# A change to a kernel

A Trainium2 kernel in raw Bass. Each change is traced through the code before it is run; then its result is given, and at the end why.

## The inputs

From the reference program:

~~~python
D_MODEL = 1024
BATCH = 1
SEQ = 256
DEPTH = 2
HEAD_DIM = 64
ROPE_THETA = 500000.0
ROT_DIM = HEAD_DIM // 4
GRID_W = 64
EPS = 1e-6
NEG_INF = -1e30
QBLK = 128
A_HEADS = 3 * D_MODEL // (4 * HEAD_DIM)
A_WIDTH = A_HEADS * HEAD_DIM
A_PATTERNS = ((128, 1), (512, 4), (2048, 16))
B_GROUP_DIM = 64
B_GROUPS = D_MODEL // (4 * B_GROUP_DIM)
B_WIDTH = B_GROUPS * B_GROUP_DIM
B_CHUNK = 128
EVEN_IN = 3 * A_WIDTH + 2 * B_WIDTH
C_HEADS = D_MODEL // (2 * HEAD_DIM)
C_Q_RANK = D_MODEL // 4
C_KV_RANK = D_MODEL // 8
C_NOPE = HEAD_DIM
C_ROPE = HEAD_DIM // 2
C_V = HEAD_DIM
D_HEADS = D_MODEL // (2 * HEAD_DIM)
D_KV_HEADS = 2
D_GROUP = D_HEADS // D_KV_HEADS
D_THETA = 10000.0
ODD_IN = C_Q_RANK + C_KV_RANK + C_ROPE + (D_HEADS + 2 * D_KV_HEADS) * HEAD_DIM
N_EXPERTS = 16
EC_FACTOR = 2
EXPERT_FF = 512
N_Q_HEADS = 8
N_KV_HEADS = 2
GROUP = N_Q_HEADS // N_KV_HEADS
WINDOW = 128
ATTN_BLOCK = WINDOW
Q_WIDTH = N_Q_HEADS * HEAD_DIM
KV_WIDTH = N_KV_HEADS * HEAD_DIM
def setup_inputs(seed=0):
    out = dict(first_inputs(seed))
    for name, value in second_inputs(seed + 1).items():
        if name != "x":
            out[name + "_2"] = value
    return out
def setup_inputs(seed=0):
    import zlib
    import numpy as np
    out = dict(_drawn_inputs(seed))
    spreads = {}
    factors = {'even_gmlp_norm': 2.966,
     'even_b_spatial': 2.881,
     'odd_cq_norm': 8.0,
     'odd_ckv_norm': 8.0,
     'odd_dq_norm': 8.0,
     'odd_dk_norm': 8.0,
     'norm_ffn1_2': 4.677,
     'norm_mix_2': 3.495,
     'norm_ffn2_2': 5.541,
     'attn_sinks_2': 18.126,
     'conv_ln_g_2': 22.343,
     'conv_ln_b_2': 23.126,
     'gate_a_b_2': 51.319,
     'gate_x_b_2': 33.801,
     'norm_final_2': 22.141,
     'conv_b_b_2': 8.0,
     'lru_conv_b_2': 4.944,
     'rel_bias_2': 3.226}
    for name, (base, spread) in spreads.items():
        noise = np.random.default_rng([zlib.crc32(name.encode()), seed]).standard_normal(out[name].shape)
        drawn = base * np.exp(spread * noise) if base else spread * noise
        out[name] = jnp.asarray(drawn.astype(out[name].dtype))
    for name, factor in factors.items():
        out[name] = (out[name] * factor).astype(out[name].dtype)
    return out
~~~

## The kernel

This version passes the check below. Parts that the changes do not touch are left out, as marked.

~~~python
from contextlib import ExitStack
import concourse.bass as bass
import numpy as np
from concourse import mybir
F32 = mybir.dt.float32
F32R = mybir.dt.float32r
ACT = mybir.ActivationFunctionType
ALU = mybir.AluOpType
AX = mybir.AxisListType
P = 128
T = 256
NT = T // P
D = 1024
KD = D // P
SLOT = 4096
RING = 6
EPS, LN_EPS = 1e-6, 1e-5
OFF = -1e30
E, CAP = 16, 32
GRP = P // CAP
# ... lines 21 to 31 left out
HELD = ((2, 0), (2, 1), (2, 2), (3, 0), (3, 1))
AHEAD = len(HELD)
# ... lines 34 to 36 left out
START, N_SLOTS = {}, 0
for _name, _n in STAGES:
    START[_name] = N_SLOTS
# ... lines 40 to 47 left out
    at, out = 0, {}
# ... lines 49 to 55 left out
def build(nc, stream, ahead, params, consts, buckets, final_rows, x_in, out):
    ctx = ExitStack()
    with ctx:
        def sb(name, shape, dt=F32):
            return ctx.enter_context(nc.sbuf_tensor(name, shape, dt))
        def sem(name):
            return ctx.enter_context(nc.semaphore(name))
# ... lines 63 to 78 left out
        bank = [ctx.enter_context(nc.psum_tensor(f"bank{i}", [P, 512], F32)) for i in range(8)]
# ... lines 80 to 84 left out
        ident, flip = cc("ident"), cc("flip")
        gains = pc("gains").rearrange("p (n k) -> p n k", k=KD)
        W = work
# ... lines 88 to 114 left out
        slot_in = [sem(f"slot_in{i}") for i in range(RING)]
        slot_used = [sem(f"slot_used{i}") for i in range(RING)]
# ... lines 117 to 127 left out
        turned = sem("turned")
        turn_out = [sem("turn_out_act"), sem("turn_out_dve")]
# ... lines 130 to 140 left out
        probs_done = sem("probs_done")
        probs_turned = sem("probs_turned")
        probsT_done = sem("probsT_done")
# ... lines 144 to 151 stand in the diff
        hcur_out = [sem("hcur_out_act"), sem("hcur_out_dve")]
        expert_gu = sem("expert_gu")
        expert_silu = sem("expert_silu")
# ... lines 155 to 197 left out
        def loaded(eng, n):
            eng.wait_ge(slot_in[n % RING], 16 * (n // RING + 1))
        def used(eng, n):
            eng.wait_ge(slot_used[n % RING], n // RING + 1)
        def release(ins, n):
            ins.then_inc(slot_used[n % RING], 1)
# ... lines 204 to 217 left out
        route_T = cat[:, :, :].rearrange("p a b -> p (a b)").rearrange("p (k t) -> p k t", k=KD)
# ... lines 219 to 311 left out
        scan_a, scan_b, chosen, placed = (W[0:E, 12544 + T * i:12544 + T * (i + 1)] for i in range(4))
        ones = W[0:E, 13568:13568 + T]
# ... lines 314 to 316 left out
        pick_g = region(14336, (NT, P))
        aff = region(14592, (NT, E))
        posT = region(14624, (NT, E))
        top8 = W[0:E, 14656:14664]
# ... lines 321 to 326 stand in the diff
        TURNS, TURN_AT = [], {}
        for name, groups in (("n0", raw_groups()), ("a", A_GROUPS), ("cat_a", gated_group()), ("n1", route_groups(1)),
                             ("n2", raw_groups()), ("c1", C1_GROUPS), ("c2", C2_GROUPS), ("c3", C3_GROUPS),
# ... lines 330 to 332 left out
            TURN_AT[name] = (len(TURNS), len(TURNS) + len(groups))
            TURNS += groups
        SPLIT_TURNS = ("n0", "cat_a", "n2", "n4", "cat_s", "n6", "n7", "n8", "n9")
        TURN_DONE, totals = [], {}
        for name, (first, end) in TURN_AT.items():
# ... lines 338 to 341 left out
        def turn_pe(pe, name, lo=0, hi=None):
            first, end = TURN_AT[name]
            for g in range(first + lo, end if hi is None else first + hi):
                if g >= 4:
                    pe.wait_ge(*TURN_DONE[g - 4])
                for src, at, rows, cols in TURNS[g][0]:
                    out = bank[g % 4][0:rows, at:at + cols]
                    if name == "s1" and g == end - 1:
                        last = nc.tensor.matmul(out, src, flip, start=True, stop=True)
                    else:
                        last = nc.tensor.transpose(out, src, ident)
                last.then_inc(turned, 1)
        def turn_evac(eng, which, name, lo=0, hi=None):
            first, end = TURN_AT[name]
            for g in range(first + lo, end if hi is None else first + hi):
                if g % 2 != which:
                    continue
                eng.wait_ge(turned, g + 1)
                for dst, (rows, at, n), gain in TURNS[g][1]:
                    src = bank[g % 4][0:rows, at:at + n]
                    if which == 0:
                        last = nc.scalar.activation(dst, src, ACT.Copy, scale=1.0 if gain is None else gain)
                    elif gain is None:
                        last = nc.vector.tensor_copy(dst, src)
                    else:
                        last = nc.vector.tensor_scalar(dst, src, gain, None, ALU.mult)
                last.then_inc(turn_out[which], 1)
# ... lines 369 to 375 left out
        def split_evac(eng, which, name, j):
            g = TURN_AT[name][0] + j - CAT_FROM.get(name, 0)
            if which == 0:
                eng.wait_ge(turned, g + 1)
            else:
                eng.wait_ge(turn_hi, TURN_DONE[g][1])
            left_lo = cat_lo if name.startswith("cat") else norm_lo
            for kk in range(2):
# ... lines 384 to 389 left out
                gain = None if name.startswith("cat") else gains[:, int(name[1:]), k:k + 1]
# ... lines 391 to 397 left out
            last.then_inc(turn_lo if which else turn_hi, 1)
        def turns_out(eng, name):
            first, end = TURN_AT[name]
            for g in range(max(first, end - 2), end):
                eng.wait_ge(*TURN_DONE[g])
# ... lines 403 to 435 left out
        def split_high(act, name, u, it=0):
# ... lines 437 to 439 left out
            elif u % 4 == 0 or (name == "a_in" and u == 3):
                act.wait_ge(slot_in[n % RING], 16 * (n // RING + 1) + 16 * it)
            if u >= depth(name) or name in FOLLOWS_UNITS or name == "r_out":
                act.wait_ge(unit_used, UNIT_BASE[name] + u - depth(name) + 1 + PASS_UNITS * it)
            nc.scalar.activation(high_buf(name, u), raw_unit(name, u), ACT.Copy).then_inc(hi_done, 1)
        def split_low(v, name, u, it=0):
# ... lines 446 to 449 left out
            low.then_inc(slot_used[n % RING] if slot_end(name, u) else lo_done, 1)
        def high_ready(pe, name, u, it=0):
            pe.wait_ge(hi_done, UNIT_BASE[name] + u + 1 + PASS_UNITS * it)
        def low_ready(pe, name, u, it=0):
            n = START[name] + u // 4
            if slot_end(name, u):
                pe.wait_ge(slot_used[n % RING], n // RING + 1 + it)
            else:
                pe.wait_ge(lo_done, LOW_BASE[name] + low_count(name, u) + (PASS_UNITS - RING) * it)
        PROJ, PROJ_AT = [], {}
        SPLIT_PROJ = {"a_in": "n0", "a_out": "cat_a", "c_in": "n2", "c_out": "cat_c", "s_out": "cat_s", "r_out": None}
        TURNED_FROM = {"cat_a": 3, "cat_c": 4, "cat_s": 2}
        def left_ready(pe, name, j):
            turns = SPLIT_PROJ[name]
# ... lines 464 to 469 left out
        def plain(n, width, last=True):
# ... lines 471 to 492 left out
        def split_stage(m):
            for name in SPLIT_PROJ:
                first, end = PROJ_AT[name]
# ... lines 496 to 517 left out
        def split_proj_pe(pe, name, after=None, rows_done=None):
# ... lines 519 to 521 left out
            for m in range(first, end):
# ... lines 523 to 548 left out
                for j in range(4):
# ... lines 550 to 572 left out
                    for kk in range(2):
                        for t in range(NT):
                            mm = nc.tensor.matmul(proj_bank(m, t)[:, 0:width], left_hi[:, 2 * j + kk, t * P:(t + 1) * P],
                                                  low[:, kk, 0:width], start=False, stop=(j == 3 and kk == 1),
                                                  skip_group_check=True)
# ... lines 578 to 580 left out
        def split_proj(eng, which, name, dst=None, midway=None, after=None, among=None, evac=None, factor=None):
            first, end = PROJ_AT[name]
# ... lines 583 to 615 left out
        def proj_copy_one(eng, m, t, dst, scalar=None):
# ... lines 617 to 631 left out
        def proj_copy(eng, name, t, dst):
            first, end = PROJ_AT[name]
# ... lines 634 to 639 left out
        def residual_add(v, name, rows_done=None):
            first, end = PROJ_AT[name]
            for m in range(first, end):
                for t in range(NT):
# ... lines 644 to 654 left out
                    else:
                        add.then_inc(x_ready if m == end - 1 and t == 1 else proj_free[t], 1)
        X_SOURCE = [(x_loaded[1], 16), (x_ready, 1), (scatter_added, 1), (x_ready, 2), (scatter_added, 2), (x_ready, 3),
                    (x_ready, 4), (x_ready, 5), (x_ready, 6), (x_ready, 7), (x_ready, 8), (x_ready, 9)]
        TAILS = ["a_out", "c_out", "ffn0", "s_out", "ffn1", "ffn2", "r_out", "ffn3"]
        PARTS, TAIL_AT, count, tails = {}, {}, 0, 0
        for p, name in ((1, "a_out"), (2, "moe0"), (3, "c_out"), (4, "moe1"), (6, "ffn0"), (7, "s_out"), (8, "ffn1"),
                        (9, "ffn2"), (10, "r_out"), (11, "ffn3")):
            if name.endswith("_out"):
                first, end = PROJ_AT[name]
# ... lines 665 to 677 left out
        PARTS[0] = [(x_loaded[0], 16), (x_loaded[1], 16), (x_loaded[0], 16)]
# ... lines 679 to 686 left out
        SS, MS, RS = 64, 68, 70
        ROWS = [(0, slice(0, 512)), (0, slice(512, 1024)), (1, slice(0, 512)), (1, slice(512, 1024))]
        HALVES = [(0, slice(0, 512)), (1, slice(0, 512)), (0, slice(512, 1024)), (1, slice(512, 1024))]
        ORDER = {6: ROWS, 9: ROWS, 11: ROWS}
# ... lines 691 to 700 left out
        def norm_act(act, p, name):
            scratch, stage = W[:, 13824:14848], STAGE_AFTER.get(name)
            done = SQUARES[p][0]
            for i in range(3):
                t, cols = ORDER[p][i]
                at = SS + 2 * t + cols.start // 512
                act.wait_ge(*PARTS[p][i])
# ... lines 708 to 725 left out
            nc.scalar.activation(xn[:, 0, 0:512], x[:, 0, 0:512], ACT.Copy, scale=stat[:, RS:RS + 1]).then_inc(xn_done[0], 1)
            if late:
                act.wait_ge(*X_SOURCE[p])
                split_high(act, stage, 0)
            act.wait_ge(power_out, POWERS[name + "b"] + 1)
            nc.scalar.activation(xn[:, 1, 512:1024], x[:, 1, 512:1024], ACT.Copy,
                                 scale=stat[:, RS + 1:RS + 2]).then_inc(xn_done[0], 1)
# ... lines 733 to 737 left out
            nc.gpsimd.tensor_tensor(stat[:, dst:dst + w], stat[:, src:src + w], cc("half")[:, 0:w],
                                    ALU.pow).then_inc(power_out, 1)
        def norm_sums(v, p):
            v.wait_ge(*X_SOURCE[p])
# ... lines 742 to 747 left out
        def row_sums(v, p):
            v.wait_ge(*X_SOURCE[p])
# ... lines 750 to 755 left out
        def route_norm_act(act, p, q):
            scratch = W[:, 13824:14848]
            for i in range(3):
                t, cols = HALVES[i]
                act.wait_ge(*PARTS[p][i])
                if i == 2:
# ... lines 762 to 781 stand in the diff
            v.wait_ge(power_out, POWERS[name] + 1)
            nc.vector.tensor_scalar(xn[:, 0, 512:1024], x[:, 0, 512:1024], stat[:, RS:RS + 1], None,
                                    ALU.mult).then_inc(xn_done[1], 1)
# ... lines 785 to 795 left out
        rows, rows_sq = W[:, 0:D], W[:, 2048:2048 + D]
        x_sq = [W[:, 1024:1536], W[:, 1536:2048], W[:, 4096:4608], W[:, 4608:5120]]
        ZX, ZZ, ZM, ZR = 80, 84, 88, 104
        def quarter_ready(eng, p, i):
            eng.wait_ge(*(PARTS[p][i] if i < 3 else X_SOURCE[p]))
        def raw_turn_pe(pe, name, i):
            t = HALVES[i][0]
            quarter_ready(pe, RAW[name], i)
            for j in (2 * (i // 2), 2 * (i // 2) + 1):
# ... lines 805 to 807 left out
                if t == 1:
                    last.then_inc(turned, 1)
# ... lines 810 to 815 left out
        def scale_act(act, name):
            n = 1 + SCALED_HIDDEN.index(name)
            act.wait_ge(scale_turned, n)
            nc.scalar.activation(row_scale, bank[1][:, 0:T], ACT.Copy).then_inc(scale_out, 1)
        def raw_norm_act(act, name):
            p = RAW[name]
            scratch = W[:, 0:1024] if p == 10 else W[:, 13824:14848]
            for i in range(2):
                t, cols = HALVES[i]
# ... lines 825 to 829 left out
        def row_stats_act(act, name):
            p = RAW[name]
            for i in range(2):
                t, cols = HALVES[i]
# ... lines 834 to 836 left out
        def row_stats_dve(v, name):
            p = RAW[name]
            for i in (2, 3):
                t, cols = HALVES[i]
# ... lines 841 to 847 left out
        def c_in_ahead(eng, which):
# ... lines 849 to 851 left out
            for j in range(EARLY):
                split_evac(eng, which, "n2", j)
                if j == 0:
                    eng.wait_ge(*X_SOURCE[2])
                part_of(eng, "c_in", j)
        def raw_norm_dve(v, name, early=0):
# ... lines 858 to 860 left out
            for i in (2, 3):
                t, cols = HALVES[i]
# ... lines 863 to 871 left out
        def double_norm_act(act):
            def square(i):
                t, cols = HALVES[i]
# ... lines 875 to 878 left out
            nc.scalar.activation(rows_sq, rows, ACT.Square).then_inc(rows_squared, 1)
# ... lines 880 to 887 left out
        def double_norm_dve(v):
            def weighted_sum(i):
                cols = HALVES[i][1]
# ... lines 891 to 917 left out
        def norm_pe(pe, q):
            name = f"n{q}"
            first, end = TURN_AT[name]
# ... lines 921 to 942 left out
        HEADS = {
# ... lines 944 to 955 left out
        PAIRS = {name: len(heads) // 2 for name, heads in HEADS.items()}
        PAIR_AT = {"a": 0, "c": PAIRS["a"], "s": PAIRS["a"] + PAIRS["c"]}
# ... lines 958 to 1109 left out
        def rope(v, items, half, signal=None, at=TMP, scratch=W):
# ... lines 1111 to 1193 left out
        def a_mix_pe(pe):
            def after(c, j):
# ... lines 1196 to 1205 left out
                elif c == 4:
                    pe.wait_ge(turn_src, 2)
                    turn_pe(pe, "a")
            split_proj_pe(pe, "a_in", after)
            projected(pe, "a_in")
            turns_out(pe, "a")
# ... lines 1212 to 1218 stand in the diff
        def c_up_dst(t):
            return lambda c: (upq[:, t, 0:512], upq[:, t, 512:768], kc[:, t, :, 0:HD], vC[:, t, :])[c]
        def c_mix_dve(v):
            def latents():
                v.wait_ge(proj_free[0], freed(C_IN, 0))
                v.wait_ge(proj_free[1], freed(C_IN, 1))
                for t in range(NT):
                    for i, cols in enumerate((slice(0, 256), slice(256, 384))):
                        last = nc.vector.tensor_tensor_reduce(xnf[:, 768 + 384 * t + cols.start:768 + 384 * t + cols.stop], uC[:, t, cols],
                                                              uC[:, t, cols], 1.0, 0.0, ALU.mult, ALU.add,
# ... lines 1229 to 1244 left out
            def gained(t, c):
                at, n = (512, 512) if c == 1 else (1024, P)
                v.wait_ge(squared, 2 * (c - 1) + t + 1)
                gain = nc.vector.scalar_tensor_tensor(uC[:, t, at:at + n], proj_bank(C_IN + c, t)[:, 0:n],
                                                      stat[:, RS + t:RS + t + 1], pc("dgain")[:, at - 512:at - 512 + n],
                                                      ALU.mult, ALU.mult)
                return gain.then_inc(heads_out, 1)
# ... lines 1252 to 1338 left out
        def c_mix_pe(pe):
# ... lines 1340 to 1346 left out
            split_proj_pe(pe, "c_in", after)
            projected(pe, "c_up")
            pe.wait_ge(turn_src, 4)
            turn_pe(pe, "c2")
            turns_out(pe, "c2")
            pe.wait_ge(heads_out, 2 * NT)
            def head_turn():
                pe.wait_ge(turn_src, 5)
# ... lines 1355 to 1361 stand in the diff
            back = sum(1 for at in HELD if not first or at < (e, 0))
            n = n0 + 3 * e - back + (0 if first else 3 * GRP)
# ... lines 1364 to 1367 left out
                three.append(None if (e, i) in HELD else n)
                n += 0 if (e, i) in HELD else 1
# ... lines 1370 to 1397 stand in the diff
            mm.then_inc(route_pe, 1)
            pe.wait_ge(route_dve, d + 3)
            for t in range(NT):
# ... lines 1401 to 1407 stand in the diff
                    for gg in range(2):
                        for t in range(NT):
# ... lines 1410 to 1416 stand in the diff
                    na, nb, nd = moe_slots(n0, e, first)
# ... lines 1418 to 1424 stand in the diff
                    def spent(mm, n):
                        if n is None:
                            mm.then_inc(ahead_used, 1)
                        else:
                            release(mm, n)
                    for half, n in enumerate((na, nb)):
                        if e == 0:
                            pe.wait_ge(hcur_out[half], 4 * l + 1 + g)
                        w = weights(half, n).rearrange("p (k m c) -> p k m c", k=4, m=2)
                        for kk in range(4):
                            for j in range(4):
                                mm = nc.tensor.matmul(bank[4 + e % 2][32 * j:32 * j + 32, 0:256],
                                                      hcur[:, 4 * half + kk, e * CAP:(e + 1) * CAP],
                                                      w[:, kk, :, j * P:(j + 1) * P],
                                                      start=(half == 0 and kk == 0), stop=(half == 1 and kk == 3),
                                                      skip_group_check=True)
                        if half == 0:
# ... lines 1442 to 1449 stand in the diff
                        pe.wait_ge(y_out[0], 4 * seen + e)
                        pe.wait_ge(y_out[1], 4 * seen + e)
                    for j in range(4):
                        for i in range(4):
                            mm = nc.tensor.matmul(bank[7][32 * i:32 * i + 32, 0:256],
                                                  actT_e[:, e % 2, j * CAP:(j + 1) * CAP],
                                                  w[:, j, i * 256:(i + 1) * 256], start=(j == 0), stop=(j == 3),
                                                  skip_group_check=True)
# ... lines 1458 to 1460 left out
                    if first and e == 1:
                        others()
# ... lines 1463 to 1468 stand in the diff
                    half, t = divmod(i, 2)
                    mm = nc.tensor.matmul(bank[2 * t + half][:, :], pcur[:, t * P:(t + 1) * P],
                                          ybuf[:, half * 512:(half + 1) * 512], start=first, stop=True,
# ... lines 1472 to 1481 stand in the diff
                last = nc.scalar.activation(hcur[:, k, :], bank[4][:, k * P:(k + 1) * P], ACT.Copy,
                                            scale=gains[:, q, k:k + 1])
            last.then_inc(hcur_out[0], 1)
        def moe_act(act, l, n0):
# ... lines 1486 to 1488 left out
            for t in range(NT):
                last = nc.scalar.activation(aff[:, t, :], route_bank[l][t][:, 0:E], ACT.Exp,
                                            scale=stat[:, RS + t:RS + t + 1], bias=stat[:, 72 + t:73 + t], accum_out=stat[:, 74 + t:75 + t])
            last.then_inc(route_act, 1)
            hcur_act(act, l, q)
            def others():
# ... lines 1495 to 1506 stand in the diff
                        act.wait_ge(ahead_used, AHEAD * l + HELD.index((e, 2)) + 1)
                    else:
                        act.wait_ge(slot_used[nd % RING], nd // RING + 1 + (0 if first else 2 * (g - 1)))
                    for i in range(2):
                        last = nc.scalar.activation(ybuf[32 * e:32 * e + 32, i * 256:(i + 1) * 256],
                                                    bank[7][32 * i:32 * i + 32, 0:256], ACT.Copy)
                    last.then_inc(y_out[0], 1)
                    if first and e == 1:
                        others()
                    if first and e == 2 and l == 1:
# ... lines 1517 to 1525 stand in the diff
                last = nc.vector.tensor_scalar(hcur[:, k, :], bank[5][:, (k - 4) * P:(k - 3) * P], gains[:, q, k:k + 1],
                                               None, ALU.mult)
            last.then_inc(hcur_out[1], 1)
        def moe_dve(v, l, n0):
            q = 1 if l == 0 else 3
            s, a = 5 * l, 2 * l
            v.wait_ge(route_pe, s + 1)
            for t in range(NT):
                last = nc.vector.tensor_reduce(stat[:, 72 + t:73 + t], route_bank[l][t][:, 0:E], AX.X, ALU.max, negate=True)
# ... lines 1535 to 1540 left out
            v.wait_ge(route_pe, s + 2)
            nc.vector.memset(ones, 1.0)
            step(v, nc.vector.tensor_copy(scan_a, rank_bank[l][0][0:E, 0:T]))
            src, dst = scan_a, scan_b
            for _ in range(CAP // 8):
                step(v, nc.vector.max(top8, src))
                step(v, nc.vector.match_replace(dst, top8, src, -1.0))
                src, dst = dst, src
            step(v, nc.vector.tensor_scalar(chosen, src, -1.0, None, ALU.is_equal))
            step(v, nc.vector.tensor_tensor_scan(dst, ones, chosen, 0.0, ALU.mult, ALU.add))
            nc.vector.tensor_tensor(placed, dst, chosen, ALU.mult).then_inc(route_dve, 1)
            v.wait_ge(route_pe, s + 3)
            def picked(places, first, end):
# ... lines 1554 to 1568 left out
            for t in range(NT):
                last = nc.vector.tensor_tensor(pickg[:, t, :].rearrange("p (e c) -> p e c", e=E),
                                               pick[:, t, :].rearrange("p (e c) -> p e c", e=E),
                                               aff[:, t, :].unsqueeze(2).to_broadcast([P, E, CAP]), ALU.mult)
            last.then_inc(route_dve, 1)
            v.wait_ge(route_dve, 6 * l + 5)
            for t in range(NT):
                nc.vector.tensor_scalar(pick[:, t, P:], pick[:, t, P:], stat[:, RS + t:RS + t + 1], None, ALU.mult)
            def others():
# ... lines 1578 to 1584 stand in the diff
                    v.wait_ge(expert_silu, 4 * seen + e + 1)
                    nc.vector.tensor_tensor(act_e[:, e % 2, :], silu_e[:, e % 2, :], bank[4 + e % 2][:, P:2 * P],
# ... lines 1587 to 1592 stand in the diff
                        v.wait_ge(ahead_used, AHEAD * l + HELD.index((e, 2)) + 1)
                    else:
                        v.wait_ge(slot_used[nd % RING], nd // RING + 1 + (0 if first else 2 * (g - 1)))
                    for i in range(2, 4):
                        last = nc.vector.tensor_copy(ybuf[32 * e:32 * e + 32, i * 256:(i + 1) * 256],
                                                     bank[7][32 * i:32 * i + 32, 0:256])
                    last.then_inc(y_out[1], 1)
# ... lines 1600 to 1608 stand in the diff
                    v.wait_ge(scattered, 4 * l + 5)
                else:
                    v.wait_ge(scatter_part, 12 * l + 10 + i)
                xs = x[:, t, cols]
                nc.vector.tensor_tensor(xs, bank[2 * t + cols.start // 512][:, :], xs,
                                        ALU.add).then_inc(scatter_added if i == 3 else x_part, 1)
        def moe_pool(pool, l):
# ... lines 1616 to 1624 stand in the diff
        def hidden_bank(f, which):
            return bank[5 - f % 2 + 2 * which]
        def ffn_pe(pe, i):
            base, name = FT * i, f"ffn{i}"
            turns, first = FFN_TURNS[name], TURN_AT[FFN_TURNS[name]][0]
            def parts(u):
                return (half(name, u).rearrange("p (k c) -> p k c", k=KD) for half in (high_buf, low_buf))
            def hidden(f, u, which, it):
                out = hidden_bank(f, which)[:, 0:T]
# ... lines 1634 to 1642 left out
            def first_hidden():
                units = [(hidden_bank(0, which)[:, 0:T], *parts(u)) for which, u in enumerate((gate_unit(0), up_unit(0)))]
                def by_high(j):
                    pe.wait_ge(turn_hi, TURN_DONE[first + j][1])
# ... lines 1647 to 1650 left out
                def by_low(j):
                    pe.wait_ge(*TURN_DONE[first + j])
# ... lines 1653 to 1688 left out
            def down(f, it=0):
# ... lines 1690 to 1703 left out
                for j in range(4):
                    t, half = j // 2, j % 2
# ... lines 1706 to 1710 left out
                for j in range(4):
                    t, half = j // 2, j % 2
# ... lines 1713 to 2076 left out
        def r_gates_act(act):
# ... lines 2078 to 2095 left out
            nc.scalar.activation(tnh, tnh, ACT.Sqrt, scale=-1.0).then_inc(rec_act, 1)
# ... lines 2097 to 2104 left out
            for j in range(4):
                act.wait_ge(rec_out, j + 1)
                nc.scalar.activation(rec_left[:, 2 * j:2 * j + 2, :], tnh[:, 2 * j:2 * j + 2, :], ACT.Copy).then_inc(rec_hi, 1)
# ... lines 2108 to 2196 left out
        def _(sp):
            first, early = PCOL["gains"][1], CCOL["eps"][1]
            sp.dma_start(con[:, 0:early], consts[:, 0:early]).then_inc(const_in, 16)
            sp.dma_start(par[:, 0:first], params[:, 0:first]).then_inc(const_in, 16)
            for t in range(NT):
                sp.dma_start(x[:, t, :], x_in[t * P:(t + 1) * P, :]).then_inc(x_loaded[t], 16)
# ... lines 2203 to 2205 left out
            for s in range(1, RING):
                if s == 2:
                    sp.dma_start(con[:, early:], consts[:, early:]).then_inc(params_in, 16)
                    sp.dma_start(par[:, first:], params[:, first:]).then_inc(params_in, 16)
                sp.dma_start(ring[:, s, :], stream[s, :, :]).then_inc(slot_in[s], 16)
            def refill(n):
                sp.wait_ge(slot_used[n % RING], n // RING)
                sp.dma_start(ring[:, n % RING, :], stream[n, :, :]).then_inc(slot_in[n % RING], 16)
            def refills(first, end):
                aligned = -(-first // RING) * RING
                for n in range(first, min(aligned, end)):
                    refill(n)
                if aligned // RING < end // RING:
                    with sp.Fori(aligned // RING, end // RING) as r:
                        for s in range(RING):
                            sp.wait_ge(slot_used[s], r)
                            sp.dma_start(ring[:, s, :], stream[bass.ds(r * RING + s, 1), :, :]
# ... lines 2223 to 2234 stand in the diff
                sp.dma_start(kept_slot[:, :], ahead[AHEAD * l + AHEAD - 1, :, :]).then_inc(ahead_in[AHEAD - 1], 16)
# ... lines 2236 to 2246 stand in the diff
                sp.wait_ge(signal, value)
                sp.dma_start(out[t * P:(t + 1) * P, :], x[:, t, :]).then_inc(stored, 16)
            sp.wait_ge(stored, 16 * NT)
        @block.scalar
        def _(act):
            def norm(p, q):
                norm_act(act, p, f"n{q}")
                if f"n{q}" not in SPLIT_TURNS:
                    turn_evac(act, 0, f"n{q}")
# ... lines 2256 to 2309 left out
        def _(pool):
            pool.wait_ge(const_in, 32)
            for name in POWERS:
                src, dst, w = {"gmlp": (80, 104, 8), "latents": (80, 104, 4), "heads_q": (84, 108, 16), "heads_k": (100, 124, 4), "ln": (80, 104, 4), "f0": (ZM, ZR, 4)}\
# ... lines 2314 to 2340 left out
def rope_table(pos, width, theta):
    half = width // 2
# ... lines 2343 to 2358 left out
        "ident": np.eye(P), "flip": np.eye(P)[::-1], "band": tiles(band * 8),
# ... lines 2360 to 2375 left out
def rows(v):
# ... lines 2377 to 2397 left out
def weight_stream(i):
    s = np.zeros((N_SLOTS, P, SLOT), np.float32)
    ahead = np.zeros((2 * AHEAD, P, SLOT), np.float32)
    def put(n, pieces):
        w, at = s[n].reshape(P, KD, 512), 0
# ... lines 2403 to 2467 left out
    stream, ahead = weight_stream(i)
# ... lines 2469 to 2480 left out
~~~

## The check

Each version is built for the chip and then run in the instruction-level simulator with its race detector on. The run must end, and the outputs must be finite and agree with the reference within bounds. A version can fail by a data race, a semaphore race, a deadlock, NaN or inf, wrong values, a read of memory that it has not written, or a refusal by the build. The simulator fills memory that was never written with NaN and refuses most reads of bytes that still belong to an earlier tile.

## Change 1, to the kernel above

~~~diff
--- before.py
+++ after.py
@@ -144,8 +144,9 @@
         heads_done = sem("heads_done")
         norm_done = sem("norm_done")
         cat_hi, cat_low = sem("cat_hi"), sem("cat_low")
+        row_turned, row_out = sem("row_turned"), [sem("row_out_act"), sem("row_out_dve")]
         route_pe, route_act, route_dve = sem("route_pe"), sem("route_act"), sem("route_dve")
-        staged = sem("staged")
+        picked, staged = sem("picked"), sem("staged")
         ahead_in = [sem(f"ahead_in{i}") for i in range(AHEAD)]
         ahead_used = sem("ahead_used")
         gathered = sem("gathered")
@@ -321,6 +322,8 @@
         ahead_buf = [region(0, (SLOT,)), region(SLOT, (SLOT,)),
                      nc.alloc_sbuf_tensor_at("ahead2", [P, SLOT], F32, offset=xn_base),
                      nc.alloc_sbuf_tensor_at("ahead3", [P, SLOT], F32, offset=cat_base), kept_slot]
+        AHEAD_LOADS = (1, 2, 1, 2, 1)
+        EARLY_COLS = 1536
         silu_f = region(2048, (2, T))
         act_f = region(2560, (2, T))
         up_f = region(5120, (2, T))
@@ -762,20 +765,42 @@
                     act.wait_ge(sq_act, SQUARES[p][0] + 1)
                 nc.scalar.activation(scratch[:, 512 * (i % 2):512 * (i % 2) + 512], x[:, t, cols], ACT.Square, scale=D ** -0.5,
                                      accum_out=stat[:, SS + i:SS + i + 1]).then_inc(sq_act, 1)
-                if i:
-                    turn_evac(act, 0, f"n{q}", 2 * i - 2, 2 * i)
+                if i == 1:
+                    turn_evac(act, 0, f"n{q}", 0, 2)
+            for t in range(NT):
+                route_rows_out(act, 0, q, t)
         def route_dve_norm(v, p, q):
+            route_rows_out(v, 1, q, 0)
             norm_sums(v, p)
-            turn_evac(v, 1, f"n{q}", 2, 4)
+            route_rows_out(v, 1, q, 1)
             v.wait_ge(power_out, POWERS[f"n{q}"] + 1)
-        def route_turn_pe(pe, p, q, half):
-            if half == 0:
-                pe.wait_ge(*PARTS[p][0])
-                pe.wait_ge(*PARTS[p][1])
+        def route_turn_pe(pe, p, q):
+            pe.wait_ge(*PARTS[p][0])
+            pe.wait_ge(*PARTS[p][1])
+            turn_pe(pe, f"n{q}", 0, 2)
+        def route_rows_pe(pe, p, q, t):
+            pe.wait_ge(*(X_SOURCE[p] if t else PARTS[p][2]))
+            for j in (2, 3):
+                g = TURN_AT[f"n{q}"][0] + j
+                pe.wait_ge(*TURN_DONE[g - 2 if t else g - 4])
+                for src, at, rows, cols in TURNS[g][0][t::2]:
+                    mm = nc.tensor.transpose(bank[(g - 2 * t) % 4][0:rows, at:at + cols], src, ident)
+                mm.then_inc(turned if t else row_turned, 1)
+        def route_rows_out(eng, which, q, t):
+            l, first = q // 2, TURN_AT[f"n{q}"][0] + 2
+            g = first + (first + which) % 2
+            if t:
+                eng.wait_ge(turned, g + 1)
             else:
-                pe.wait_ge(*PARTS[p][2])
-                pe.wait_ge(*X_SOURCE[p])
-            turn_pe(pe, f"n{q}", 2 * half, 2 * half + 2)
+                eng.wait_ge(row_turned, 2 * l + 1 + g - first)
+            cols = slice(t * P, (t + 1) * P)
+            for dst, (rows, at, n), gain in TURNS[g][1]:
+                bank_cols = bank[(g - 2 * t) % 4][:, at + t * P:at + (t + 1) * P]
+                if which:
+                    last = nc.vector.tensor_scalar(dst[:, cols], bank_cols, gain, None, ALU.mult)
+                else:
+                    last = nc.scalar.activation(dst[:, cols], bank_cols, ACT.Copy, scale=gain)
+            last.then_inc(turn_out[which] if t else row_out[which], 1)
         def norm_dve(v, p, q):
             name, stage = f"n{q}", STAGE_AFTER.get(f"n{q}")
             row_sums(v, p)
@@ -1212,7 +1237,7 @@
             def gated_turn():
                 turn_pe(pe, "cat_a")
             attend_pe(pe, "a", gated_turn)
-            split_proj_pe(pe, "a_out", rows_done=lambda: route_turn_pe(pe, 1, 1, 0))
+            split_proj_pe(pe, "a_out", rows_done=lambda: route_turn_pe(pe, 1, 1))
         ropeC = cc("ropeC").rearrange("p (n t c) -> p n t c", n=2, t=NT)
         ropeD = cc("ropeD").rearrange("p (n t c) -> p n t c", n=2, t=NT)
         C_IN = PROJ_AT["c_in"][0]
@@ -1355,7 +1380,7 @@
                 turn_pe(pe, "c3")
                 turns_out(pe, "c3")
             attend_pe(pe, "c", head_turn)
-            split_proj_pe(pe, "c_out", rows_done=lambda: route_turn_pe(pe, 3, 3, 0))
+            split_proj_pe(pe, "c_out", rows_done=lambda: route_turn_pe(pe, 3, 3))
         router = pc("router").rearrange("p (l k e) -> p l k e", l=2, k=KD)
         iota = cc("iota")
         def moe_slots(n0, e, first):
@@ -1370,28 +1395,34 @@
             return three
         route_bank = [[bank[4 + 2 * t + PROJ_AT[name][0] % 2] for t in range(NT)] for name in ("a_out", "c_out")]
         rank_bank = [[bank[5 + 2 * t - PROJ_AT[name][0] % 2] for t in range(NT)] for name in ("a_out", "c_out")]
-        def gather_pe(pe, chosen_at):
-            for k in range(KD):
+        def gather_pe(pe, half):
+            for k in range(4 * half, 4 * half + 4):
                 for t in range(NT):
-                    mm = nc.tensor.matmul(bank[4 + k // 4][:, (k % 4) * P:(k % 4 + 1) * P], x[:, t, k * P:(k + 1) * P],
-                                          chosen_at(t), start=(t == 0), stop=(t == NT - 1))
-                if k % 4 == 3:
-                    mm.then_inc(gathered, 1)
+                    mm = nc.tensor.matmul(bank[4 + half][:, (k % 4) * P:(k % 4 + 1) * P], x[:, t, k * P:(k + 1) * P],
+                                          pick_g[:, t, :], start=(t == 0), stop=(t == NT - 1))
+            mm.then_inc(gathered, 1)
         def moe_pe(pe, l, n0):
             s, a, d = 5 * l, 2 * l, 6 * l
             p = q = 1 + 2 * l
             turns = TURN_AT[f"n{q}"][0]
-            def logits(ks):
-                for k in ks:
-                    if k % 2 == 0:
+            def logit(k, t):
+                return nc.tensor.matmul(route_bank[l][t][:, 0:E], route_T[:, k, t * P:(t + 1) * P],
+                                        router[:, l, k, :], start=(k == 0), stop=(k == KD - 1), skip_group_check=True)
+            route_rows_pe(pe, p, q, 0)
+            for k in range(4):
+                if k % 2 == 0:
+                    pe.wait_ge(*TURN_DONE[turns + k // 2])
+                for t in range(NT):
+                    logit(k, t)
+            route_rows_pe(pe, p, q, 1)
+            for t in range(NT):
+                for k in range(4, KD):
+                    if t:
                         pe.wait_ge(*TURN_DONE[turns + k // 2])
-                    for t in range(NT):
-                        mm = nc.tensor.matmul(route_bank[l][t][:, 0:E], route_T[:, k, t * P:(t + 1) * P],
-                                              router[:, l, k, :], start=(k == 0), stop=(k == KD - 1))
-                return mm
-            logits(range(4))
-            route_turn_pe(pe, p, q, 1)
-            logits(range(4, 8)).then_inc(route_pe, 1)
+                    else:
+                        pe.wait_ge(row_out[(turns + k // 2) % 2], l + 1)
+                    mm = logit(k, t)
+            mm.then_inc(route_pe, 1)
             pe.wait_ge(route_dve, d + 2)
             for t in range(NT):
                 mm = nc.tensor.transpose(rank_bank[l][0][0:E, t * P:(t + 1) * P], aff[:, t, :], ident)
@@ -1401,7 +1432,8 @@
                 mm = nc.tensor.transpose(rank_bank[l][1][:, t * E:(t + 1) * E], placed[:, t * P:(t + 1) * P], ident[0:E, 0:E])
             mm.then_inc(route_pe, 1)
             pe.wait_ge(route_dve, d + 4)
-            gather_pe(pe, lambda t: pick_g[:, t, :])
+            gather_pe(pe, 0)
+            gather_pe(pe, 1)
             def others():
                 pe.wait_ge(route_dve, d + 5)
                 for b in range(2):
@@ -1410,7 +1442,7 @@
                             mm = nc.tensor.transpose(bank[b][:, gg * T + t * P:gg * T + (t + 1) * P],
                                                      pickg[:, t, (2 * b + gg) * P:(2 * b + gg + 1) * P], ident)
                     mm.then_inc(route_pe, 1)
-            def group(g, first):
+            def group(g, first, last=False):
                 seen = 4 * l + g
                 later = 0 if first else 32 * (g - 1)
                 for e in range(GRP):
@@ -1418,7 +1450,7 @@
                     def weights(i, n):
                         if n is None:
                             b = HELD.index((e, i))
-                            pe.wait_ge(ahead_in[b], 16 * (l + 1))
+                            pe.wait_ge(ahead_in[b], 16 * AHEAD_LOADS[b] * (l + 1))
                             return ahead_buf[b]
                         pe.wait_ge(slot_in[n % RING], 16 * (n // RING + 1) + later)
                         return slot(n)
@@ -1442,8 +1474,14 @@
                             spent(mm, na)
                         else:
                             mm.then_inc(expert_gu, 1)
+                    ahead_gather = e == GRP - 1 and not last
+                    if ahead_gather:
+                        pe.wait_ge(picked, 3 * l + g + 1)
+                        gather_pe(pe, 0)
                     pe.wait_ge(expert_act, 4 * seen + e + 1)
                     nc.tensor.transpose(bank[6][:, 0:P], act_e[:, e % 2, :], ident).then_inc(expert_turned, 1)
+                    if ahead_gather:
+                        gather_pe(pe, 1)
                     pe.wait_ge(expert_actT, 4 * seen + e + 1)
                     w = weights(2, nd).rearrange("p (j c) -> p j c", j=4)
                     if e >= 1:
@@ -1463,6 +1501,8 @@
                 if first:
                     pe.wait_ge(route_act, a + 2)
                     pe.wait_ge(route_dve, d + 6)
+                else:
+                    pe.wait_ge(staged, 3 * l + g)
                 pe.wait_ge(y_out[0], 4 * seen + 4)
                 pe.wait_ge(y_out[1], 4 * seen + 4)
                 for i in range(4):
@@ -1472,10 +1512,9 @@
                                           skip_group_check=True)
                     mm.then_inc(scattered if i == 3 else scatter_part, 1)
             group(0, True)
-            with pe.Fori(1, E // GRP) as g:
-                pe.wait_ge(staged, 3 * l + g)
-                gather_pe(pe, lambda t: pick_g[:, t, :])
+            with pe.Fori(1, E // GRP - 1) as g:
                 group(g, False)
+            group(E // GRP - 1, False, True)
         def hcur_act(act, l, q, g=0):
             act.wait_ge(gathered, 8 * l + 1 + 2 * g)
             for k in range(4):
@@ -1495,12 +1534,14 @@
                 act.wait_ge(route_pe, s + 4)
                 nc.scalar.activation(pcur, bank[0][:, 0:T], ACT.Copy)
                 nc.scalar.activation(putT[:, 1, :], bank[0][:, T:2 * T], ACT.Copy).then_inc(route_act, 1)
-            def group(g, first):
+            def group(g, first, last=False):
                 seen = 4 * l + g
                 for e in range(GRP):
                     nd = moe_slots(n0, e, first)[2]
                     act.wait_ge(expert_gu, 4 * seen + e + 1)
                     nc.scalar.activation(silu_e[:, e % 2, :], bank[4 + e % 2][:, 0:P], ACT.Silu).then_inc(expert_silu, 1)
+                    if e == GRP - 1 and not last:
+                        hcur_act(act, l, q, g + 1)
                     if e == 0:
                         act.wait_ge(scattered, seen + 1)
                     if nd is None:
@@ -1517,9 +1558,9 @@
                         act.dma_start(W[:, 0:D], bass.AP(tensor=final_rows.tensor, offset=0, ap=[[0, P], [1, D]]))\
                            .then_inc(final_in, 16)
             group(0, True)
-            with act.Fori(1, E // GRP) as g:
-                hcur_act(act, l, q, g)
+            with act.Fori(1, E // GRP - 1) as g:
                 group(g, False)
+            group(E // GRP - 1, False, True)
         def hcur_dve(v, l, q, g=0):
             v.wait_ge(gathered, 8 * l + 2 + 2 * g)
             for k in range(4, KD):
@@ -1578,7 +1619,7 @@
                 v.wait_ge(route_pe, s + 5)
                 nc.vector.tensor_copy(putT[:, 2:4, :].rearrange("p a b -> p (a b)"),
                                       bank[1][:, :]).then_inc(route_dve, 1)
-            def group(g, first):
+            def group(g, first, last=False):
                 seen = 4 * l + g
                 for e in range(GRP):
                     nd = moe_slots(n0, e, first)[2]
@@ -1587,6 +1628,8 @@
                                             ALU.mult).then_inc(expert_act, 1)
                     v.wait_ge(expert_turned, 4 * seen + e + 1)
                     nc.vector.tensor_copy(actT_e[:, e % 2, :], bank[6][:, 0:P]).then_inc(expert_actT, 1)
+                    if e == GRP - 1 and not last:
+                        hcur_dve(v, l, q, g + 1)
                     if e == 0:
                         v.wait_ge(scattered, seen + 1)
                     if nd is None:
@@ -1600,9 +1643,9 @@
                     if first and e == 1:
                         others()
             group(0, True)
-            with v.Fori(1, E // GRP) as g:
-                hcur_dve(v, l, q, g)
+            with v.Fori(1, E // GRP - 1) as g:
                 group(g, False)
+            group(E // GRP - 1, False, True)
             for i in range(4):
                 t, cols = HALVES[i]
                 if i == 3:
@@ -1616,9 +1659,11 @@
             pool.wait_ge(route_act, 2 * l + 2)
             pool.wait_ge(route_dve, 6 * l + 6)
             with pool.Fori(1, E // GRP) as g:
+                pool.wait_ge(gathered, 8 * l + 2 * g)
+                for t in range(NT):
+                    copy = nc.gpsimd.tensor_copy(pick_g[:, t, :], W[:, bass.ds(g * P + 8192 + 512 * t, P)])
+                copy.then_inc(picked, 1)
                 pool.wait_ge(scattered, 4 * l + g + 1)
-                for t in range(NT):
-                    nc.gpsimd.tensor_copy(pick_g[:, t, :], W[:, bass.ds(g * P + 8192 + 512 * t, P)])
                 nc.gpsimd.tensor_copy(pcur, W[:, bass.ds(g * T + 10240, T)]).then_inc(staged, 1)
         NEXT_FFN = {"ffn1": "ffn2", "ffn2": "r_in"}
         FFN_TURNS = {"ffn0": "n4", "ffn1": "n6", "ffn2": "n7", "ffn3": "n9"}
@@ -2223,12 +2268,22 @@
                                          .rearrange("a p n -> (a p) n")).then_inc(slot_in[s], 16)
                 for n in range(max(aligned, end // RING * RING), end):
                     refill(n)
+            def ahead_part(l, i, first, end):
+                sp.dma_start(ahead_buf[i][:, first:end], ahead[AHEAD * l + i, :, first:end]).then_inc(ahead_in[i], 16)
+            def load_early(l):
+                name = "c" if l else "a"
+                if l:
+                    sp.wait_ge(ahead_used, AHEAD * l)
+                ahead_part(l, 3, SLOT // 2, SLOT)
+                sp.wait_ge(heads_done, PAIR_AT[name] + PAIRS[name])
+                ahead_part(l, 0, 0, SLOT)
+                ahead_part(l, 1, 0, EARLY_COLS)
             def load_ahead(l):
                 sp.wait_ge(x_ready, l + 1)
-                for i in range(AHEAD - 1):
-                    if i == AHEAD - 2:
-                        sp.wait_ge(route_pe, 5 * l + 1)
-                    sp.dma_start(ahead_buf[i][:, :], ahead[AHEAD * l + i, :, :]).then_inc(ahead_in[i], 16)
+                ahead_part(l, 1, EARLY_COLS, SLOT)
+                ahead_part(l, 2, 0, SLOT)
+                sp.wait_ge(route_pe, 5 * l + 1)
+                ahead_part(l, 3, 0, SLOT // 2)
             def load_kept(l):
                 if l:
                     sp.wait_ge(ahead_used, AHEAD * l)
@@ -2236,11 +2291,15 @@
             marks = [START["moe0"] + RING, START["moe1"] + RING]
             refills(RING, RING + 2)
             load_kept(0)
-            refills(RING + 2, marks[0])
+            refills(RING + 2, START["moe0"] + 4)
+            load_early(0)
+            refills(START["moe0"] + 4, marks[0])
             load_ahead(0)
             refills(marks[0], START["moe1"] + 1)
             load_kept(1)
-            refills(START["moe1"] + 1, marks[1])
+            refills(START["moe1"] + 1, START["moe1"] + 4)
+            load_early(1)
+            refills(START["moe1"] + 4, marks[1])
             load_ahead(1)
             refills(marks[1], N_SLOTS)
             for t, (signal, value) in enumerate(((x_half, 1), (x_ready, 10))):
~~~

### Trace

1. Hunks in order.
   - Semaphores: adds `row_turned`, `row_out` (two) and `picked`.
   - Constants: `AHEAD_LOADS = (1, 2, 1, 2, 1)` and `EARLY_COLS = 1536`.
   - Router norm: the turns of groups 2 and 3 split by row tile (`route_rows_pe`, `route_rows_out`); banks `g % 4` and `(g - 2) % 4`.
   - Callers of `route_turn_pe` lose the half argument.
   - `gather_pe` takes a half: bank 4 or 5.
   - `moe_pe`: logits reordered; the wait on `ahead_in` is scaled; gathers for group g+1 move into expert 3 of group g; the wait on `staged` moves to the scatter.
   - ACT and DVE: `hcur_act` and `hcur_dve` move into expert 3; loops become `Fori(1, 3)` plus a static group 3.
   - Pool: pick copies wait on `gathered` and increment `picked`; the `pcur` copy alone increments `staged`.
   - SP: `load_early` sends part of the ahead buffers sooner.

2. Split turns, PE side. With F the first turn of n1, t=0 gives g=F+2 and F+3, waits on `TURN_DONE[g - 4]`, writes banks (F+2)%4 and (F+3)%4, and increments `row_turned`. For t=1 it waits on `TURN_DONE[g - 2]`, that is groups F and F+1 evacuated, and writes banks F%4 and (F+1)%4, incrementing `turned`. Could t=1 overwrite a bank that ACT still reads? The `TURN_DONE[g - 2]` wait closes it. `turned` still reaches F+4 after four groups.

3. Split turns, evacuation. `g = first + (first + which) % 2`: for even `first`, ACT takes `first` and DVE `first + 1`; for odd `first`, ACT takes `first + 1` and DVE `first`. So g % 2 equals `which`, agreeing with `turn_evac`. The wait `row_turned >= 2 * l + 1 + g - first` is 1 or 2 at l=0 and 3 or 4 at l=1, against two increments a layer. `turn_out` gets its one increment per group at t=1, so later `TURN_DONE` totals hold. The slice `[t::2]` and the column `at + t * P` suppose k-major sources with T-wide destinations; `route_groups` is left out, so this is not decided by printed lines.

4. Does DVE deadlock by taking `route_rows_out(v, 1, q, 0)` before `norm_sums`? It needs `row_turned`, which PE raises after `PARTS[p][2]`, an earlier residual part. PE needs nothing from `norm_sums` there. ACT takes t=0 and t=1 after its three squares, and PE raises t=1 after `X_SOURCE[p]` without needing a power. No cycle appears.

5. Logits. t=0 accumulates in one bank and t=1 in another (`bank[4 + 2 * t + ...]`), so each `start` at k=0 clears bits in its own bank only; the Trainium skill's PSUM page limits that clearing to the bank and quadrants written. For t=0, k=4..7 waits on `row_out[...] >= l + 1`, one increment per engine per layer. For t=1 it waits on `TURN_DONE`. Every column of `route_T` is written before its read. Their evacuations also precede any later use of banks 0 to 3.

6. Gather ahead, banks. At e=3 the gates write bank 5 (4 + 3 % 2). `gather_pe(pe, 0)` writes bank 4, last read for e=2; PE has already passed `expert_act >= 4 * seen + 3`, and DVE's multiply waits on `expert_silu`, so both readers are finished. `gather_pe(pe, 1)` writes bank 5 after `expert_act >= 4 * seen + 4`, so the e=3 readers are finished too. Next group, e=0 writes bank 4 after `hcur_out[0]`, and e=1 writes bank 5 after `hcur_out[1]` was waited for in e=0.

7. Is `hcur` overwritten while expert 3's gates read it? `hcur_act` waits `gathered >= 8l + 1 + 2(g + 1)`. For l=0, g=0 that is 3, raised by a gather issued behind the e=3 gates. The Trainium skill's TensorE page states that matmuls complete in program order, so the gates have finished. DVE waits for 4. The last trip, g=2, asks 7 and 8, against eight increments a layer. `hcur_out` rises once from the prologue and thrice after: PE's `4 * l + 1 + g` matches at 1 to 4.

8. Pool chain, l=0. Trip g=1 waits `gathered >= 2`, the prologue gathers, then rewrites `pick_g`; `picked` becomes 1, which PE at group 0 asks for (3l + g + 1 = 1). It then waits `scattered >= 2`, copies `pcur`, and `staged` becomes 1; PE at group 1 asks for 1 before its scatter. Trip 2: `gathered >= 4`, reached in group 0; `picked` = 2, asked in group 1. Trip 3: `gathered >= 6`, `picked` = 3, asked in group 2; `staged` = 3, asked in group 3. The constant `4l + g + 1` fits the final DVE wait `4l + 5`: one increment precedes the first group.

9. Could the first `picked` wait hang? Pool first needs `route_dve >= 6l + 6` and `route_act >= 2l + 2`, which the `others` calls at e=1 raise, before PE's wait at e=3. ACT raises `expert_silu` for e=3 before blocking in `hcur_act`; DVE raises `expert_act` and `expert_actT` before blocking in `hcur_dve`. So PE reaches both gathers. `pick_g` is two copies with the increment on the second; each Q7 core works through them in order on its own partitions.

10. Static group 3. `later = 32 * (3 - 1) = 64` and `2 * (g - 1) = 4` are what the register form gave. Twelve slots a group is two ring turns, so slot waits do not move. `not last` stops a gather for a group 4.

11. Ahead counts. Per layer, buffer 1 gets `0:1536` and `1536:4096`; buffer 3 gets `2048:4096` and `0:2048`; buffers 0, 2 and 4 get one load. Waits are 32(l+1) for the two-part ones and 16(l+1) otherwise. The DMA page warns about two transfers in flight on one semaphore; here only the full total is waited for, so no partial sum can satisfy it. For l=1 the early loads follow `ahead_used >= 5`.

12. What do the early loads overwrite? `ahead3`'s first half is `route_T` and stays behind `route_pe >= 5l + 1`. Its second half lies past `cat`; for l=0 it goes out with only ring progress in front. Buffer 0 and 1536 columns of buffer 1 cover W[0:5632] after `heads_done`, while `a_out` or `c_out` runs. The neighbours of `cat` and the homes of the split-projection buffers are left out, so no conflict can be shown. The 1536 cut and the withheld half suggest bounds drawn around live data.

13. Does blocking on `heads_done` starve a consumer? Slots up to `START["moe0"] + 3` are already requested, and attention and the out projection use only slots below `START["moe0"]`. The same holds for moe1, so SP resumes.

14. Weighing: every printed count, bank and buffer handover closes. The riskiest new access is the early DMA into W[0:5632] and the tail of `ahead3`, guarded by `heads_done` and ring progress, with its co-tenants unprinted. Among printed accesses the riskiest is the bank 5 gather, closed by `pe.wait_ge(expert_act, 4 * seen + e + 1)`. The forecast is a pass, with a data race in the early loads as the main alternative.

Verdict before the run: it passes the check (chance of passing: 70 in 100).

### Result

The version deadlocked.

~~~text
DeadlockException: Deadlock detected!
simulate(): machine quiescent with 8 timeline(s) still parked — deadlock:
  Core 0: PE waits for ACT, ACT waits for PE.
  The program has branches, so an instruction said to be still to come may never run.
  Core 0: PE is stuck at I-13688 (FusedRegOps, just before kernel.py:1468): hcur_out_act (Sem173) is 1 and must be >= 2. ACT I-794 (Activation, kernel.py:1521) would add 1, but comes 176 instructions after I-513, where ACT is stuck.
  Core 0: ACT is stuck at I-513 (Activation, kernel.py:1542): expert_gu (Sem175) is 4 and must be >= 5. PE I-6320 (Matmult, kernel.py:1468) would add 1, but comes 33 instructions after I-13688, where PE is stuck; 19 more instructions would add to it.
  Core 0: SP is stuck at I-13642 (FusedRegOps, just before kernel.py:2267): slot_used3 (Sem117) is 2 and must be >= 3. PE I-6302 (Matmult, kernel.py:1468) would add 1, but comes 16 instructions after I-13688, where PE is stuck; 19 more instructions would add to it.
  Core 0: PL is stuck at I-13682 (FusedRegOps, just before kernel.py:1667): scattered (Sem182) is 2 and must be >= 3. PE I-6546 (Matmult, kernel.py:1510) would add 1, but comes 231 instructions after I-13688, where PE is stuck; 4 more instructions would add to it.
  Core 0: DVE is stuck at I-2414 (TensorTensor, kernel.py:1627): expert_silu (Sem176) is 4 and must be >= 5. ACT I-513 (Activation, kernel.py:1542) would add 
~~~

## Trying a fix

PE waits in group 1 for `hcur_out_act` to reach 2; it is 1. ACT is already at expert 0 of group 1, waiting for `expert_gu` to reach 5; DVE there waits for `expert_silu` 5; its line is cut off at ACT's increment. So ACT left group 0 without the `hcur_act` call. The change's parameter `last=False` is the fault: ACT's and DVE's groups bind the same name with `last = nc.scalar.activation(ybuf[...` and `last = nc.vector.tensor_copy(ybuf[...`. From expert 0 on it holds an instruction, so at expert 3 `not last` is false and neither `hcur` copy is built. PE's group binds `mm`, so its gathers stay. Both engines need the flag intact; renaming the local there suffices and leaves signatures and calls alone.

~~~diff
--- before.py
+++ after.py
@@ -1550,7 +1550,7 @@
                         act.wait_ge(slot_used[nd % RING], nd // RING + 1 + (0 if first else 2 * (g - 1)))
                     for i in range(2):
-                        last = nc.scalar.activation(ybuf[32 * e:32 * e + 32, i * 256:(i + 1) * 256],
+                        copy = nc.scalar.activation(ybuf[32 * e:32 * e + 32, i * 256:(i + 1) * 256],
                                                     bank[7][32 * i:32 * i + 32, 0:256], ACT.Copy)
-                    last.then_inc(y_out[0], 1)
+                    copy.then_inc(y_out[0], 1)
                     if first and e == 1:
                         others()
@@ -1638,7 +1638,7 @@
                         v.wait_ge(slot_used[nd % RING], nd // RING + 1 + (0 if first else 2 * (g - 1)))
                     for i in range(2, 4):
-                        last = nc.vector.tensor_copy(ybuf[32 * e:32 * e + 32, i * 256:(i + 1) * 256],
+                        copy = nc.vector.tensor_copy(ybuf[32 * e:32 * e + 32, i * 256:(i + 1) * 256],
                                                      bank[7][32 * i:32 * i + 32, 0:256])
-                    last.then_inc(y_out[1], 1)
+                    copy.then_inc(y_out[1], 1)
                     if first and e == 1:
                         others()
~~~

With the flag intact, groups 0 to 2 each build both `hcur` copies at expert 3, so `hcur_out` reaches 4 in a layer and PE's waits for 1 to 4 are met. Group 3 still skips them. The patch adds no wait or buffer. What remains is what the deadlock hid: the bank 4 and 5 handovers, which close by count, and layer 1's early loads, whose neighbours are not printed. A pass is the likelier outcome. Chance of passing: 82 in 100.

The patched version passed the check.

The run confirms that renaming the local in the ACT and DVE bodies ends the deadlock, and that layer 1's early loads pass the simulator; the patched version was not run on a chip. It cures the fault and gives up no part of the change. The forecast's "The patch adds no wait" is false of the built program: each restored `hcur` call brings its wait on `gathered`. Renaming the flag parameter in the ACT and DVE bodies, at its definition and in its test, would mend it as well, since the calls pass it by position.

## Why change 1 failed

The rule that decides the case is Python's name binding, read from the code itself: a parameter is an ordinary local of the function, and an assignment in a loop replaces it for every later trip. Before the change `group` had no such flag and `hcur_act` stood unguarded in the `Fori` body, so the same assignments were harmless. A chip would be harmed: the increments are absent from the program itself, and the Trainium skill's page on debugging hangs lists unsatisfiable semaphore waits as a cause. That is not run.

The trace in hindsight. Steps 7 and 9 went wrong together. Step 7 says `hcur_out` "rises once from the prologue and thrice after"; step 9 has ACT and DVE "blocking in `hcur_act`" and in `hcur_dve`. Both assume that the guarded calls are emitted, without evaluating `not last` at e=3. Step 10's "`not last` stops a gather for a group 4" is true of PE, but the step does not try the same test in the ACT and DVE bodies.

Walking one trip through the builder's Python values, and not the semaphore values alone, shows the skipped calls.

Steps 6 and 8 hold for the program as meant, which is what the patched version builds; the message's `scattered` of 2 agrees with step 8. Step 14's "every printed count, bank and buffer handover closes" falls with step 7. Its main alternative, a data race in the early loads, did not appear in the run that passed.

To carry over. When a change adds a flag parameter to a builder function, check whether the body assigns that name before a test of it, on the same loop trip or an earlier one, and evaluate the test where it matters before counting the increments it guards.
